# A change to a kernel

A Trainium2 kernel in Tile for eight cores. Each change is traced through the code before it is run; then its result is given, and at the end why.

## The inputs

From the reference program:

~~~python
D_MODEL = 1024
BATCH = 1
SEQ = 2048
DEPTH = 2
GRID_W = 64
CTX_LEN = 256
HEAD_DIM = 64
BLOCK_Q = 128
ROPE_THETA = 10000.0
EPS = 1e-6
NEG_INF = -1e30
A_HEADS = 8
A_KV_HEADS = 2
B_HEADS = 8
NA_ROWS = 8
NA_COLS = 16
C_HEADS = 4
D_HEADS = 8
D_KV_HEADS = 2
D_WINDOW = 128
MIX_EVEN = (A_HEADS + B_HEADS) * HEAD_DIM
MIX_ODD = C_HEADS * 2 * HEAD_DIM + D_HEADS * HEAD_DIM
EVEN_SPLITS = (A_HEADS * HEAD_DIM, A_KV_HEADS * HEAD_DIM, A_KV_HEADS * HEAD_DIM,
               B_HEADS * HEAD_DIM, B_HEADS * HEAD_DIM, B_HEADS * HEAD_DIM, MIX_EVEN)
ODD_SPLITS = (C_HEADS * 2 * HEAD_DIM, C_HEADS * 2 * HEAD_DIM, C_HEADS * 2 * HEAD_DIM,
              D_HEADS * HEAD_DIM, D_KV_HEADS * HEAD_DIM, D_KV_HEADS * HEAD_DIM, MIX_ODD)
IN_EVEN = sum(EVEN_SPLITS)
IN_ODD = sum(ODD_SPLITS)
N_EVEN = (DEPTH + 1) // 2
N_ODD = DEPTH // 2
SCALE = HEAD_DIM ** -0.5
kernel_name = 'hybrid_prefix_dit_block'
_drawn_inputs = setup_float32
def setup_float32(seed: int = 0) -> dict:
    key = jax.random.key(0)
    ks = jax.random.split(key, 17)
    f32 = jnp.float32
    def nrm(k, shape, s):
        return jax.random.normal(k, shape, f32) * s
    return {
        'x': nrm(ks[0], (BATCH, SEQ, D_MODEL), 1.0),
        'c': nrm(ks[1], (BATCH, D_MODEL), 1.0),
        'ctx': nrm(ks[2], (BATCH, CTX_LEN, D_MODEL), 1.0),
        'c_ctx': nrm(ks[3], (D_MODEL,), 1.0),
        'w_mod': nrm(ks[4], (DEPTH, D_MODEL, 3 * D_MODEL), 0.5 * D_MODEL ** -0.5),
        'b_mod': nrm(ks[5], (DEPTH, 3 * D_MODEL), 0.02),
        'w_in_even': nrm(ks[6], (N_EVEN, D_MODEL, IN_EVEN), D_MODEL ** -0.5),
        'w_out_even': nrm(ks[7], (N_EVEN, MIX_EVEN, D_MODEL), MIX_EVEN ** -0.5),
        'a_q_norm': 1.0 + nrm(ks[8], (N_EVEN, HEAD_DIM), 0.02),
        'a_k_norm': 1.0 + nrm(ks[9], (N_EVEN, HEAD_DIM), 0.02),
        'b_rpb': nrm(ks[10], (N_EVEN, B_HEADS, 2 * NA_ROWS - 1, 2 * NA_COLS - 1), 0.1),
        'w_in_odd': nrm(ks[11], (N_ODD, D_MODEL, IN_ODD), D_MODEL ** -0.5),
        'w_out_odd': nrm(ks[12], (N_ODD, MIX_ODD, D_MODEL), MIX_ODD ** -0.5),
        'c_lambda': nrm(ks[13], (N_ODD, 4, HEAD_DIM), 0.1),
        'c_subln': 1.0 + nrm(ks[14], (N_ODD, 2 * HEAD_DIM), 0.02),
        'd_sinks': nrm(ks[15], (N_ODD, D_HEADS), 0.5),
        'final_norm': 1.0 + nrm(ks[16], (D_MODEL,), 0.02),
    }
def setup_float32(seed=0):
    import zlib
    import numpy as np
    out = dict(_drawn_inputs(seed))
    spreads = {}
    factors = {'ctx': 3.459,
     'b_mod': 4.96,
     'a_q_norm': 8.0,
     'a_k_norm': 8.0,
     'b_rpb': 42.059,
     'c_lambda': 8.0,
     'c_subln': 37.469,
     'd_sinks': 64.0,
     'final_norm': 8.107}
    for name, (base, spread) in spreads.items():
        noise = np.random.default_rng([zlib.crc32(name.encode()), seed]).standard_normal(out[name].shape)
        drawn = base * np.exp(spread * noise) if base else spread * noise
        out[name] = jnp.asarray(drawn.astype(out[name].dtype))
    for name, factor in factors.items():
        out[name] = (out[name] * factor).astype(out[name].dtype)
    return out
def setup_inputs():
    return {k: jnp.asarray(v).astype(jnp.bfloat16) for k, v in setup_float32(0).items()}
~~~

## The kernel

This version passes the check below. Parts that the changes do not touch are left out, as marked.

~~~python
import numpy as np
import ml_dtypes
import concourse.bass as bass
from concourse import mybir
from concourse.kernels.custom_comms.mesh import tile_mesh_allgather_device, tile_mesh_alltoall_device
F32, BF = mybir.dt.float32, mybir.dt.bfloat16
AF = mybir.ActivationFunctionType
ALU = mybir.AluOpType
AX = mybir.AxisListType
RG = [list(range(8))]
NT = 288
EPS = 1e-6
LAM0 = 0.8 - 0.6 * float(np.exp(-0.3))
GRP = [(0, 24), (24, 16), (40, 24)]
WIN = [0, 16, 32]
GOFF = [0, 192, 96]
POFF = [0, 128, 96]
VROW = [0, 64, 0]
UB = 644
UA = 868
UC = 580
def input_shard_spec():
    c = ("core_a", "core_b", "hbm")
    return {
        "x": (None, c, None),
        "ctx": (None, c, None),
        "w_mod": (None, None, c),
        "b_mod": (None, c),
        "b_rpb": (None, c, None, None),
    }
def _bf(a):
    return np.ascontiguousarray(a.astype(ml_dtypes.bfloat16))
def _tables():
    p = np.arange(128)
    ident = np.eye(128)
# ... lines 36 to 56 left out
    kr, kc = p // 32, p % 32
# ... lines 58 to 75 left out
    rope = np.zeros((8, 128, 2, NT), np.float32)
# ... lines 77 to 89 left out
def kernel(tc, ins, outs):
# ... lines 91 to 93 left out
    cst_d = nc.inline_tensor(cst_np, name="cst_tab")
    mb_d = nc.inline_tensor(mb_np, name="mb_tab")
# ... lines 96 to 99 left out
    V, S, G, T = nc.vector, nc.scalar, nc.gpsimd, nc.tensor
    import contextlib
    with contextlib.ExitStack() as st:
        P1 = st.enter_context(tc.sbuf_pool(name="p1", bufs=1))
        PW = st.enter_context(tc.sbuf_pool(name="pw", bufs=1))
        P2 = st.enter_context(tc.sbuf_pool(name="p2", bufs=2))
        PP = st.enter_context(tc.sbuf_pool(name="pp", bufs=3))
        PS = st.enter_context(tc.psum_pool(name="ps", bufs=2))
        PC = st.enter_context(tc.psum_pool(name="pc", bufs=2))
        PA = st.enter_context(tc.psum_pool(name="pa", bufs=2))
        st.enter_context(nc.allow_non_contiguous_dma(reason="small loads"))
        st.enter_context(nc.allow_low_precision(reason="bf16 operands"))
        def mm(o, l, r, start, stop):
            return T.matmul(o, lhsT=l, rhs=r, start=start, stop=stop, skip_group_check=True)
        def s_tile():
            return PS.tile([128, 1024], F32, name="s_ps", tag="s")
        def a_tile():
            return PA.tile([128, 512], F32, name="a_ps", tag="a")
        def c_tile():
            return PC.tile([128, 512], F32, name="c_ps", tag="c")
        def jb_tile():
            return PA.tile([128, 512], BF, name="jb_ps", tag="a")
        def wload(src, c0, n, tag):
            t = PW.tile([128, 8, n], BF, name=tag + "_w", tag=tag)
            v = src.rearrange("(k p) n -> p k n", p=128)
            for a in range(0, n, 512):
                b = min(n, a + 512)
                nc.sync.dma_start(out=t[:, :, a:b], in_=v[:, :, c0 + a:c0 + b])
            return t
        cstT = P1.tile([128, cst_np.shape[1]], BF, name="cstT")
        small = P1.tile([22, 128], BF, name="small")
        nc.scalar.dma_start(out=small[0:8, :], in_=ins["c"][0, :].rearrange("(a b) -> a b", a=8))
        nc.scalar.dma_start(out=small[8:16, :], in_=ins["c_ctx"][:].rearrange("(a b) -> a b", a=8))
        nc.scalar.dma_start(out=small[16:22, :], in_=ins["b_mod"][:, :].rearrange("l (j b) -> (l j) b", j=3))
        nc.scalar.dma_start(out=cstT[:], in_=cst_d[:, :])
        wm = [P1.tile([128, 8, 384], BF, name=f"wm{l}", tag=("r0", "r3")[l]) for l in range(2)]
        nc.sync.dma_start(out=wm[0][:], in_=ins["w_mod"][0].rearrange("(k p) n -> p k n", p=128))
        xc = PW.tile([128, 3, 1024], BF, name="xc", tag="x4")
        xin, cin = xc[:, 0:2, :], xc[0:32, 2, :]
        for t in range(2):
            nc.sync.dma_start(out=xin[:, t, :], in_=ins["x"][0, 128 * t:128 * t + 128, :])
        nc.scalar.dma_start(out=cin, in_=ins["ctx"][0])
        we = ins["w_in_even"][0]
        w_akv = wload(we, 512, 256, "wc")
        rope = P1.tile([128, 2, NT], F32, name="rope")
        nc.sync.dma_start(out=rope[:], in_=rope_d[bass.ds(pid, 1)].rearrange("o p a t -> p (o a) t"))
        w_aq = wload(we, 0, 512, "x3b")
        w_bqk = wload(we, 768, 1024, "x1")
        w_bv = wload(we, 1792, 512, "x3a")
        w_z0 = wload(we, 2304, 1024, "x2")
        ident = cstT[:, 0:128]
        blk = cstT[:, 128:256]
        ones = cstT[:, 256:384]
        perm = cstT[:, 384:512]
        selb = cstT[:, 512:640].rearrange("p (t m) -> p t m", t=8)
        seld = cstT[:, 640:978].rearrange("p (t m) -> p t m", t=13)
        trilo = cstT[:, 978:1106]
        triup = cstT[:, 1106:1234]
        eps = P1.tile([128, 1], F32, name="eps")
        G.memset(eps[:], EPS)
        scq = P1.tile([128, 1], F32, name="scq")
        G.memset(scq[0:64, :], 0.125)
        G.memset(scq[64:128, :], 1.0)
        mhalf = P1.tile([128, 8], F32, name="mhalf")
        G.memset(mhalf[:], -0.5)
        S.preload_act_table_set("natural_log_exp_and_others")
        gq = P1.tile([128, 4], F32, name="gq")
        gl = P1.tile([128, 4], BF, name="gl")
        for i, nm in enumerate(("a_q_norm", "a_k_norm")):
            for hf in range(2):
                src = ins[nm][0, :]
                nc.scalar.dma_start(out=gl[64 * hf:64 * hf + 64, 2 * i:2 * i + 1], in_=src.rearrange("(d o) -> d o", o=1))
                for b in range(4):
                    nc.scalar.dma_start(
                        out=gl[64 * hf + 16 * b:64 * hf + 16 * b + 16, 2 * i + 1:2 * i + 2],
                        in_=src[16 * (b ^ 1):16 * (b ^ 1) + 16].rearrange("(d o) -> d o", o=1))
        rp_d = nc.dram_tensor("rp_scratch", [560], BF)
        zr = P1.tile([1, 560], BF, name="zr")
        G.memset(zr[:], 0.0)
        nc.scalar.dma_start(out=zr[0:1, 48:48 + 465], in_=ins["b_rpb"][0, 0].rearrange("a b -> (a b)").unsqueeze(0))
        nc.scalar.dma_start(out=rp_d[:].unsqueeze(0), in_=zr[:])
        rT = P1.tile([128, 12, 32], BF, name="rT")
        for kr in range(4):
            base = rp_d[:]
            ap = bass.AP(base.tensor, 48 + 31 * kr - 16, [[1, 32], [31, 12], [1, 32]])
            nc.scalar.dma_start(out=rT[32 * kr:32 * kr + 32, :, :], in_=ap)
        maskb = P1.tile([128, 7, 256], BF, name="maskb", tag="bia")
        nc.scalar.dma_start(out=maskb[:], in_=mb_d[:, :].rearrange("p (v q) -> p v q", v=7))
        nc.scalar.dma_start(out=wm[1][:], in_=ins["w_mod"][1].rearrange("(k p) n -> p k n", p=128))
        smp = jb_tile()
        T.transpose(smp[:, 0:22], small[:, :], ident[0:22, 0:22])
        cT = P1.tile([128, 22], F32, name="cT")
        V.tensor_copy(out=cT[:], in_=smp[:, 0:22])
        ce = P1.tile([128, 16], F32, name="ce")
        S.activation(out=ce[:], in_=cT[:, 0:16], func=AF.Exp, scale=-1.0)
        V.tensor_scalar(out=ce[:], in0=ce[:], scalar1=1.0, scalar2=None, op0=ALU.add)
        V.reciprocal(out=ce[:], in_=ce[:])
        sc_ = P1.tile([128, 2, 8], BF, name="sc_")
        V.tensor_tensor(out=sc_[:].rearrange("p v k -> p (v k)"), in0=ce[:], in1=cT[:, 0:16], op=ALU.mult)
        mods, modv, sc1 = [], [], []
        for l in range(2):
            m_ = P1.tile([128, 8, 6], F32, name=f"mods{l}")
            mods.append(m_)
            modv.append(m_[:].rearrange("p r (j v) -> p (r j) v", j=3))
            sc1.append(P1.tile([128, 8, 2], F32, name=f"sc1{l}"))
        def modulate(l):
            modm = P1.tile([128, 3, 2], F32, name=f"modm{l}")
            mp = a_tile()
            for j in range(3):
                for k in range(8):
                    mm(mp[:, 2 * j:2 * j + 2], wm[l][:, k, 128 * j:128 * j + 128], sc_[:, :, k], j == 0 and k == 0, k == 7)
            V.tensor_tensor(out=modm[:], in0=mp[:, 0:6].rearrange("p (j v) -> p j v", j=3),
                            in1=cT[:, 16 + 3 * l:19 + 3 * l].unsqueeze(2).to_broadcast([128, 3, 2]), op=ALU.add)
            tile_mesh_allgather_device(tc, mods[l][:], modm[:].rearrange("p a b -> p (a b)"), "R p f -> S p R f", replica_groups=RG)
            V.tensor_scalar(out=sc1[l][:], in0=modv[l][:, 8:16], scalar1=1.0, scalar2=None, op0=ALU.add)
        modulate(0)
        xT = P1.tile([128, 8, NT], BF, name="xT")
# ... lines 217 to 225 left out
        def hmod(u, l):
            h = P1.tile([128, 8, NT], BF, name=f"h{l}", tag="h")
            for k in range(8):
                if k % 2:
                    S.activation(out=h[:, k, 0:256], in_=u[:, k, 0:256], func=AF.Identity, scale=sc1[l][:, k, 0:1], bias=modv[l][:, k, 0:1])
                else:
                    V.tensor_scalar(out=h[:, k, 0:256], in0=u[:, k, 0:256], scalar1=sc1[l][:, k, 0:1], scalar2=modv[l][:, k, 0:1], op0=ALU.mult, op1=ALU.add)
                V.tensor_scalar(out=h[:, k, 256:NT], in0=u[:, k, 256:NT], scalar1=sc1[l][:, k, 1:2], scalar2=modv[l][:, k, 1:2], op0=ALU.mult, op1=ALU.add)
            return h
        def sqk(src, k):
            sq = P2.tile([128, NT], BF, name="sq", tag="sq")
            if k % 2:
                S.activation(out=sq[:], in_=src[:, k, :], func=AF.Square)
            else:
                V.tensor_tensor(out=sq[:], in0=src[:, k, :], in1=src[:, k, :], op=ALU.mult)
            return sq
        def proj(lhs, rhs, n, dst, first=True):
            for k in range(8):
                mm(dst, lhs(k), rhs(k), first and k == 0, k == 7)
        def proj2(w, ca, cb, h, n, dst):
            for k in range(8):
                mm(dst[0:64, 0:n], w[:, k, ca:ca + 64], h[:, k, 0:n], k == 0, k == 7)
                mm(dst[64:128, 0:n], w[:, k, cb:cb + 64], h[:, k, 0:n], k == 0, k == 7)
# ... lines 249 to 252 left out
        rs = P2.tile([128, NT], F32, name="rs", tag="rs")
        S.activation(out=rs[:], in_=ssp[:, 0:NT], func=AF.Ln, scale=1.0 / 1024, bias=eps[:])
        rsb = P2.tile([128, NT], BF, name="rsb", tag="rsb")
        S.activation(out=rsb[:], in_=rs[:], func=AF.Exp, scale=-0.5)
        u0 = P1.tile([128, 8, NT], BF, name="u0", tag="zT")
        for k4 in range(4):
            V.tensor_tensor(out=u0[:, 2 * k4:2 * k4 + 2], in0=xT[:, 2 * k4:2 * k4 + 2], in1=rsb[:].unsqueeze(1).to_broadcast([128, 2, NT]), op=ALU.mult)
        h0 = hmod(u0, 0)
        V.tensor_copy(out=gq[:], in_=gl[:])
        tabs = {}
        tabt = P1.tile([128, 2, 2, NT], F32, name="tabt", tag="tabs")
        for i, (nm, scl) in enumerate((("q", 0.125), ("k", 1.0))):
            tb = tabt[:, i]
            for a in range(2):
                V.tensor_scalar(out=tb[:, a, :], in0=rope[:, a, :], scalar1=gq[:, 2 * i + a:2 * i + a + 1], scalar2=scl, op0=ALU.mult, op1=ALU.mult)
            tabs[nm] = tb
        def normrope(ps, tb):
            sq = P2.tile([128, NT], BF, name="sqn", tag="sq")
            S.activation(out=sq[:], in_=ps, func=AF.Square)
            ss = a_tile()
            mm(ss[:, 0:NT], blk, sq[:], True, True)
            rs = P2.tile([128, NT], F32, name="rsn", tag="rs")
            S.activation(out=rs[:], in_=ss[:, 0:NT], func=AF.Ln, scale=1.0 / 64, bias=eps[:])
            S.activation(out=rs[:], in_=rs[:], func=AF.Exp, scale=-0.5)
            qn = P2.tile([128, NT], BF, name="qn", tag="qn")
            V.tensor_tensor(out=qn[:], in0=ps, in1=rs[:], op=ALU.mult)
            rt = a_tile()
            mm(rt[:, 0:NT], perm, qn[:], True, True)
            t1 = P2.tile([128, NT], F32, name="t1", tag="t1")
            G.tensor_tensor(out=t1[:], in0=qn[:], in1=tb[:, 0, :], op=ALU.mult)
            t2 = P2.tile([128, NT], F32, name="t2", tag="t2")
            V.tensor_tensor(out=t2[:], in0=rt[:, 0:NT], in1=tb[:, 1, :], op=ALU.mult)
            return t1, t2
        aA = P1.tile([128, UA], BF, name="aA", tag="aA")
        G.memset(aA[:, 0:576], 0.0)
# ... lines 288 to 290 left out
        qr = P1.tile([128, 4, NT], BF, name="qr", tag="qr")
        qaug = P1.tile([128, 8, NT], BF, name="qaug", tag="qaug")
        G.memset(qaug[:], 0.0)
        ps = s_tile()
        proj(lambda k: w_akv[:, k, 0:128], lambda k: h0[:, k, :], NT, ps[:, 0:NT])
        pv_ = s_tile()
        for t in range(2):
            proj(lambda k: h0[:, k, 128 * t:128 * t + 128], lambda k: w_akv[:, k, 128:256], 128, pv_[:, 128 * t:128 * t + 128], t == 0)
        proj(lambda k: w_akv[:, k, 128:256], lambda k: h0[:, k, 256:288], 32, pv_[:, 512:544])
        t1, t2 = normrope(ps[:, 0:NT], tabs["k"])
        S.copy(out=aA[:, 576:836].rearrange("p (s e) -> p s e", s=4)[:, :, 0:64], in_=pv_[:, 0:256].rearrange("p (s d) -> p s d", s=4))
        S.copy(out=aA[:, 836:868], in_=pv_[:, 512:544])
        V.tensor_tensor(out=aA[0:64, 0:288], in0=t1[0:64, :], in1=t2[0:64, :], op=ALU.add)
        V.tensor_tensor(out=aA[64:128, 288:576], in0=t1[64:128, :], in1=t2[64:128, :], op=ALU.add)
        rA = P1.tile([128, 8, UA], BF, name="rA", tag="r0")
        tile_mesh_allgather_device(tc, rA[:], aA[:], "R p f -> S p R f", replica_groups=RG)
        for j2 in range(2):
            ps = s_tile()
            for j in range(2):
                proj2(w_aq, 64 * (2 * j2 + j), 256 + 64 * (2 * j2 + j), h0, NT, ps[:, 512 * j:512 * j + 512])
            for jj in range(2):
                j = 2 * j2 + jj
                t1, t2 = normrope(ps[:, 512 * jj:512 * jj + NT], tabs["q"])
                V.tensor_tensor(out=qr[:, j, :], in0=t1[:], in1=t2[:], op=ALU.add)
                G.tensor_copy(out=qaug[0:64, j, :], in_=qr[0:64, j, :])
                G.tensor_copy(out=qaug[64:128, 4 + j, :], in_=qr[64:128, j, :])
        mxn = P1.tile([128, 2, 4, 2], BF, name="mxn")
        def smax(hh):
            for qt in range(2):
                mx = P2.tile([128, 2, 5], F32, name="mx", tag="mx")
                for ch in range(5):
                    pss = s_tile()
                    n = 512 if ch < 4 else 256
                    for s in range(2):
                        r = slice(64 * s, 64 * s + 64)
                        if ch < 4:
                            kk = rA[r, 2 * ch:2 * ch + 2, 288 * s:288 * s + 256]
                        else:
                            kk = rA[r, :, 288 * s + 256:288 * s + 288]
                        mm(pss[:, 512 * s:512 * s + n], qr[r, hh, 128 * qt:128 * qt + 128], kk, True, True)
                    V.reduce_max(out=mx[:, :, ch], in_=pss[:].rearrange("p (s e) -> p s e", s=2)[:, :, 0:n], axis=AX.X)
                    yield
                V.tensor_reduce(out=mxn[:, :, hh, qt], in_=mx[:], axis=AX.X, op=ALU.max, negate=True)
            rp = a_tile()
            for qt in range(2):
                mm(rp[64:65, 128 * qt:128 * qt + 128], mxn[:, 0, hh, qt:qt + 1], ident, qt == 0, True)
                mm(rp[0:1, 128 * qt:128 * qt + 128], mxn[:, 1, hh, qt:qt + 1], ident, qt == 0, True)
            V.tensor_copy(out=qaug[64:65, hh, 0:256], in_=rp[64:65, 0:256])
            V.tensor_copy(out=qaug[0:1, 4 + hh, 0:256], in_=rp[0:1, 0:256])
            yield
        def chain(*gens):
            for g in gens:
                yield from g
        def weave(main, side, ratio):
            due = 0.0
            for _ in main:
                due += ratio
                while due >= 1.0:
                    due -= 1.0
                    next(side, None)
        def drain(g):
            for _ in g:
                pass
        aB = P1.tile([128, 8, UB], BF, name="aB", tag="r2")
        G.memset(aB[:, :, 288:UB], 1.0)
        tB = P1.tile([128, 8, NT], BF, name="tB", tag="r1")
        n2b = P1.tile([16, 1], F32, name="n2b")
        h0w = P1.tile([128, 8, 3, 128], BF, name="h0w", tag="r4")
        rB = PW.tile([128, 8, UB], BF, name="rB", tag="x4")
        def bproj():
            h0t = h0[:, :, 0:256].rearrange("p k (r c) -> p k r c", r=4)
            for w in range(3):
                V.tensor_copy(out=h0w[:, :, w, :].rearrange("p k (r c) -> p k r c", r=4), in_=h0t[:, :, :, WIN[w]:WIN[w] + 32])
            for h in range(0, 8, 2):
                ps = s_tile()
                for u in range(2):
                    proj2(w_bqk, 64 * (h + u), 512 + 64 * (h + u), h0, NT, ps[:, 512 * u:512 * u + 512])
                    yield
                S.activation(out=tB[:, h:h + 2, :], in_=ps[:].rearrange("p (u e) -> p u e", u=2)[:, :, 0:NT], func=AF.Copy, scale=scq[:])
            V.tensor_copy(out=aB[0:64, :, 0:NT], in_=tB[0:64, :, :])
            for w in range(3):
                V.tensor_copy(out=aB[64:128, :, 128 * w:128 * w + 128].rearrange("p h (r c) -> p h r c", r=4),
                              in_=tB[64:128, :, 0:256].rearrange("p h (r c) -> p h r c", r=4)[:, :, :, WIN[w]:WIN[w] + 32])
            V.tensor_copy(out=aB[64:128, :, 384:416], in_=tB[64:128, :, 256:288])
            for w in range(3):
                ps = s_tile()
                proj(lambda k: h0w[:, k, w, :], lambda k: w_bv[:, k, :], 512, ps[:, 0:512])
                S.copy(out=aB[:, :, 416 + 65 * w:416 + 65 * w + 64], in_=ps[:, 0:512].rearrange("p (h d) -> p h d", h=8))
                yield
            vcp = s_tile()
            for h in range(8):
                for k in range(8):
                    mm(vcp[0:64, 32 * h:32 * h + 32], w_bv[:, k, 64 * h:64 * h + 64], h0[:, k, 256:288], h == 0 and k == 0, k == 7)
            S.copy(out=aB[0:64, :, 611:643], in_=vcp[0:64, 0:256].rearrange("p (h q) -> p h q", h=8))
            tile_mesh_alltoall_device(tc, rB[:], aB[:], "R p S f -> S p R f", replica_groups=RG)
            modulate(1)
            yield
        def zgate(wz, h, n, z):
            for m in range(0, 8, 2):
                ps = s_tile()
                for u in range(2):
                    proj(lambda k: wz[:, k, 128 * (m + u):128 * (m + u) + 128], lambda k: h[:, k, 0:n], n, ps[:, 512 * u:512 * u + n])
                    yield
                pv = ps[:].rearrange("p (u e) -> p u e", u=2)[:, :, 0:n]
                th = P2.tile([128, 2, NT], BF, name="th", tag="th")
                S.activation(out=th[:, :, 0:n], in_=pv, func=AF.Tanh, scale=0.5)
                V.scalar_tensor_tensor(out=z[:, m:m + 2, 0:n], in0=th[:, :, 0:n], scalar=1.0, in1=pv, op0=ALU.add, op1=ALU.mult)
        zT = P1.tile([128, 8, NT], BF, name="zT0", tag="zT")
        biasb = maskb
        qs = P1.tile([128, 8, 416], BF, name="qs", tag="r3")
        kxB = P1.tile([128, 8, 32], BF, name="kxB")
        vcB = P1.tile([128, 2, 65], BF, name="vcB")
        sB = P1.tile([128, 8, NT], BF, name="sB", tag="s0")
        yB = P1.tile([128, 8, NT], BF, name="yB", tag="r4")
# ... lines 405 to 411 left out
        def onorm(acc, n, on, dup):
            rc = P2.tile([128, 4], F32, name="rc", tag="rc")
            V.reciprocal(out=rc[:, 0:n], in_=acc[:, :, 64])
            if dup:
                V.tensor_tensor(out=on, in0=acc[:, :, 0:64].unsqueeze(2).to_broadcast([128, n, 2, 64]),
                                in1=rc[:, 0:n].unsqueeze(2).unsqueeze(3).to_broadcast([128, n, 2, 64]), op=ALU.mult)
            else:
                V.tensor_tensor(out=on, in0=acc[:, :, 0:64], in1=rc[:, 0:n].unsqueeze(2).to_broadcast([128, n, 64]), op=ALU.mult)
        def battn():
# ... lines 421 to 425 left out
            for g in range(2):
                tp = jb_tile()
                vct = P2.tile([64, 4, 32], BF, name="vct", tag="vct")
# ... lines 429 to 435 left out
            for i0 in range(0, 8, 2):
# ... lines 437 to 461 left out
                pbt = PW.tile([128, 3, 1024], BF, name="pbt", tag=("x3a", "x3b")[i0 // 2 % 2])
# ... lines 463 to 471 left out
                for u in range(2):
# ... lines 473 to 484 left out
                    on = P2.tile([128, 3, 2, 64], BF, name="on", tag="on")
# ... lines 486 to 497 left out
            pc = PP.tile([128, 1024], BF, name="pc", tag="p")
# ... lines 499 to 504 left out
            on = P2.tile([128, 3, 2, 64], BF, name="on", tag="on")
# ... lines 506 to 512 left out
        vcA = P1.tile([128, 2, 2, 65], BF, name="vcA")
        G.memset(vcA[:], 1.0)
        kxA = P1.tile([128, 2, 8, 32], BF, name="kxA")
        qcx = P1.tile([128, 4, 32], BF, name="qcx")
        yT = P1.tile([128, 8, NT], BF, name="yT0", tag="yT")
        def aprep():
            for g in range(2):
                tp = jb_tile()
                vct = P2.tile([128, 4, 32], BF, name="vctA", tag="vctA")
                V.tensor_copy(out=vct[:], in_=rA[:, 4 * g:4 * g + 4, 836:868])
                T.transpose(tp[:, 0:128], vct[:].rearrange("p a b -> p (a b)"), ident)
                V.tensor_copy(out=vcA[:, g, :, 0:64], in_=tp[:, 0:128].rearrange("p (s d) -> p s d", s=2))
            for s in range(2):
                V.tensor_copy(out=kxA[:, s], in_=rA[:, :, 288 * s + 256:288 * s + 288])
            V.tensor_copy(out=qcx[:], in_=qr[:, :, 256:288])
            yield
        def kA(s, kt):
            if kt < 16:
                return rA[:, kt // 2, 288 * s + 128 * (kt % 2):288 * s + 128 * (kt % 2) + 128]
            return kxA[:, s, 4 * (kt - 16):4 * (kt - 16) + 4, :].rearrange("p a b -> p (a b)")
        def vA(s, kt):
            if kt < 16:
                a = 576 + 130 * (kt % 2) + 65 * s
                return rA[:, kt // 2, a:a + 65]
            return vcA[:, kt - 16, s, :]
        def sweep(s, h0_):
            hd = 4 * s + h0_
            acc = c_tile()
            acc4 = acc[:, 0:260].rearrange("p (i e) -> p i e", i=4)
            for k2 in range(9):
                sp = s_tile()
                for kk in range(2):
                    mm(sp[:, 512 * kk:512 * kk + 512], kA(s, 2 * k2 + kk), qaug[:, hd:hd + 2, 0:256], True, True)
                pt = PP.tile([128, 1024], BF, name="pt", tag="p")
                S.activation(out=pt[:], in_=sp[:], func=AF.Exp)
                for kk in range(2):
                    for i in range(4):
                        mm(acc4[:, i, :], pt[:, 512 * kk + 128 * i:512 * kk + 128 * i + 128], vA(s, 2 * k2 + kk), k2 == 0 and kk == 0 and i == 0, k2 == 8 and kk == 1)
                yield
            on = P2.tile([128, 2, 2, 64], BF, name="onA", tag="on")
            rc = P2.tile([128, 4], F32, name="rc", tag="rc")
            V.reciprocal(out=rc[:], in_=acc4[:, :, 64])
            V.tensor_tensor(out=on[:], in0=acc4[:, :, 0:64].rearrange("p (h t) d -> p t h d", h=2),
                            in1=rc[:].rearrange("p (h t) -> p t h", h=2).unsqueeze(3).to_broadcast([128, 2, 2, 64]), op=ALU.mult)
            tp = jb_tile()
            for qt in range(2):
                T.transpose(tp[:, 128 * qt:128 * qt + 128], on[:, qt].rearrange("p h d -> p (h d)"), ident)
            m = (4 * s + h0_) // 2
            V.scalar_tensor_tensor(out=yT[:, m, 0:256], in0=tp[:, 0:256], scalar=0.5, in1=zT[:, m, 0:256], op0=ALU.mult, op1=ALU.mult)
            yield
        def actx():
            pss = s_tile()
            mcx = P1.tile([128, 2], BF, name="mcx")
            for s in range(2):
                r = slice(64 * s, 64 * s + 64)
                mm(pss[:, 512 * s:512 * s + 256], qcx[r].rearrange("p a b -> p (a b)"), rA[r, :, 288 * s + 256:288 * s + 288], True, True)
            V.tensor_reduce(out=mcx[:], in_=pss[:].rearrange("p (s e) -> p s e", s=2)[:, :, 0:256], axis=AX.X, op=ALU.max, negate=True)
            rp = a_tile()
            mm(rp[64:65, 0:128], mcx[:, 0:1], ident, True, True)
            mm(rp[0:1, 0:128], mcx[:, 1:2], ident, True, True)
            V.tensor_copy(out=qaug[64:65, 0:4, 256:288], in_=rp[64:65, 0:128].rearrange("p (h q) -> p h q", h=4))
            V.tensor_copy(out=qaug[0:1, 4:8, 256:288], in_=rp[0:1, 0:128].rearrange("p (h q) -> p h q", h=4))
            sp = s_tile()
            for s in range(2):
                for g in range(2):
                    mm(sp[:, 256 * s + 128 * g:256 * s + 128 * g + 128], kA(s, 16 + g), qaug[:, 4 * s:4 * s + 4, 256:288], s == 0 and g == 0, True)
            pt = PP.tile([128, 1024], BF, name="pt", tag="p")
            S.activation(out=pt[:, 0:512], in_=sp[:, 0:512], func=AF.Exp)
            acc = a_tile()
            acc2 = acc[:, 0:130].rearrange("p (w e) -> p w e", w=2)
            for s in range(2):
                for g in range(2):
                    mm(acc2[:, s, :], pt[:, 256 * s + 128 * g:256 * s + 128 * g + 128], vA(s, 16 + g), s == 0 and g == 0, g == 1)
            on = P2.tile([128, 3, 2, 64], BF, name="on", tag="on")
            onorm(acc2, 2, on[:, 0:2], True)
            tp = jb_tile()
            for s in range(2):
                T.transpose(tp[:, 128 * s:128 * s + 128], on[:, s].rearrange("p a d -> p (a d)"), ident)
            for s in range(2):
                for par in range(2):
                    r = slice(64 * par, 64 * par + 64)
                    tv = tp[r, 128 * s:128 * s + 128].rearrange("p (t b q) -> p t b q", t=2, b=2)[:, :, par, :]
                    V.scalar_tensor_tensor(out=yT[r, 2 * s:2 * s + 2, 256:288], in0=tv, scalar=0.5, in1=zT[r, 2 * s:2 * s + 2, 256:288], op0=ALU.mult, op1=ALU.mult)
            yield
        mxs = chain(aprep(), smax(0), smax(1), smax(2), smax(3))
        weave(bproj(), mxs, 1.6)
        weave(zgate(w_z0, h0, NT, zT), mxs, 1.6)
        drain_b = battn()
        sw = chain(sweep(0, 0), sweep(1, 0), sweep(0, 2), sweep(1, 2), actx())
        mix = chain(mxs)
        weave(chain(mix), drain_b, 0.5)
        weave(drain_b, sw, 1.0)
        w_o0 = wload(ins["w_out_even"][0], 0, 1024, "x1")
        wo = ins["w_in_odd"][0]
        w_dkv = wload(wo, 2048, 256, "wc")
        w_ckv = wload(wo, 512, 1024, "x2")
        w_dq = wload(wo, 1536, 512, "x3a")
        w_cq = wload(wo, 0, 512, "x3b")
        w_z1 = wload(wo, 2304, 1024, "x4")
        drain(sw)
        for par in range(2):
            r = slice(64 * par, 64 * par + 64)
            V.scalar_tensor_tensor(out=yT[r, 4:8, :], in0=yB[r, :, :].rearrange("p (t b) q -> p t b q", b=2)[:, :, par, :], scalar=0.5, in1=zT[r, 4:8, :], op0=ALU.mult, op1=ALU.mult)
        x1T = xT
        ssn = a_tile()
        for m2 in range(4):
            ps = s_tile()
# ... lines 620 to 628 left out
        rsd = P1.tile([128, 3], F32, name="rsd")
        G.memset(rsd[:], 1.0)
        V.tensor_scalar(out=rsd[:, 0:2], in0=ssn[:, 0:2], scalar1=1.0 / 1024, scalar2=EPS, op0=ALU.mult, op1=ALU.add)
        V.tensor_scalar(out=rsd[0:32, 2:3], in0=ssn[0:32, 2:3], scalar1=1.0 / 1024, scalar2=EPS, op0=ALU.mult, op1=ALU.add)
        G.tensor_tensor(out=rsd[:], in0=rsd[:], in1=mhalf[:, 0:3], op=ALU.pow)
        rbp = a_tile()
        for t in range(3):
            n = 128 if t < 2 else 32
            dg = P2.tile([128, 128], BF, name="dgb", tag="dgb")
            V.tensor_scalar(out=dg[0:n, 0:n], in0=ident[0:n, 0:n], scalar1=rsd[0:n, t:t + 1], scalar2=None, op0=ALU.mult)
            mm(rbp[:, 128 * t:128 * t + n], ones[0:n, :], dg[0:n, 0:n], t == 0, True)
        rsb1 = P2.tile([128, NT], BF, name="rsb1", tag="rsb")
        S.copy(out=rsb1[:], in_=rbp[:, 0:NT])
        u1 = P1.tile([128, 8, NT], BF, name="u1", tag="zT")
# ... lines 643 to 646 left out
        def rope1(ps, n, scl, dst):
            qn = P2.tile([128, NT], BF, name="qn", tag="qn")
            S.activation(out=qn[:, 0:n], in_=ps, func=AF.Copy, scale=scl)
            rt = a_tile()
            mm(rt[:, 0:n], perm, qn[:, 0:n], True, True)
            t1 = P2.tile([128, NT], BF, name="t1b", tag="t1")
            V.tensor_tensor(out=t1[:, 0:n], in0=qn[:, 0:n], in1=ropeb[:, 0, 0:n], op=ALU.mult)
            t2 = P2.tile([128, NT], BF, name="t2b", tag="t2")
            V.tensor_tensor(out=t2[:, 0:n], in0=rt[:, 0:n], in1=rope[:, 1, 0:n], op=ALU.mult)
            V.tensor_tensor(out=dst, in0=t1[:, 0:n], in1=t2[:, 0:n], op=ALU.add)
        ropeb = P1.tile([128, 1, NT], BF, name="ropeb")
        G.tensor_copy(out=ropeb[:, 0, :], in_=rope[:, 0, :])
        aD = P1.tile([128, UC], BF, name="aD")
        G.memset(aD[:, 288:UC], 1.0)
        aCt = P1.tile([128, 4, UC], BF, name="aCt", tag="tabs")
        aC = [aCt[:, h] for h in range(4)]
        rD = P1.tile([128, 8, UC], BF, name="rD", tag="r4")
        rC = [P1.tile([128, 8, UC], BF, name=f"rC{h}", tag=f"r{h}") for h in range(4)]
        for h in range(4):
            G.memset(aC[h][:, 288:UC], 1.0)
        ps = s_tile()
# ... lines 668 to 687 left out
        qd = P1.tile([128, 4, 256], BF, name="qd", tag="qr")
        qc = P1.tile([128, 4, 256], BF, name="qc")
# ... lines 690 to 695 left out
        zT1 = P1.tile([128, 8, NT], BF, name="zT1", tag="zT")
        drain(zgate(w_z1, h1, 256, zT1))
        x1n = P1.tile([128, 2, 1024], BF, name="x1n", tag="s0")
# ... lines 699 to 704 left out
        ones32 = P1.tile([128, 128], F32, name="ones32")
        G.memset(ones32[:], 1.0)
        id32 = P1.tile([128, 128], F32, name="id32")
        G.tensor_copy(out=id32[:], in_=ident)
        gb = P1.tile([128, 1024], BF, name="gb", tag="bia")
        for m4 in range(2):
            gp = a_tile()
            for m in range(4):
                dg = P2.tile([128, 128], F32, name="dg", tag="dg")
# ... lines 714 to 719 left out
        fnb = P1.tile([128, 1024], BF, name="fnb", tag="aA")
        nc.sync.dma_start(out=fnb[:], in_=ins["final_norm"][:].partition_broadcast(128))
        sbl = P1.tile([128, 1], BF, name="sbl")
        nc.sync.dma_start(out=sbl[:], in_=ins["c_subln"][0, :].rearrange("(d o) -> d o", o=1))
        sublc = P1.tile([128, 1], F32, name="sublc")
        V.tensor_scalar(out=sublc[:], in0=sbl[:], scalar1=0.5 * (1.0 - LAM0), scalar2=None, op0=ALU.mult)
        lv = P1.tile([128, 4, 64], BF, name="lv")
        nc.sync.dma_start(out=lv[:].rearrange("p a b -> p (a b)"), in_=ins["c_lambda"][0].rearrange("a b -> (a b)").partition_broadcast(128))
        lp = P1.tile([128, 2, 64], F32, name="lp")
        V.tensor_tensor(out=lp[:], in0=lv[:, 0::2, :], in1=lv[:, 1::2, :], op=ALU.mult)
        ls = P1.tile([128, 2], F32, name="ls")
        V.reduce_sum(out=ls[:], in_=lp[:], axis=AX.X)
        S.activation(out=ls[:], in_=ls[:], func=AF.Exp)
        lam = P1.tile([128, 1], F32, name="lam")
        V.scalar_tensor_tensor(out=lam[:], in0=ls[:, 0:1], scalar=LAM0, in1=ls[:, 1:2], op0=ALU.add, op1=ALU.subtract)
        skb = P1.tile([128, 8], BF, name="skb")
        nc.sync.dma_start(out=skb[:], in_=ins["d_sinks"][0, :].partition_broadcast(128))
        skm = P1.tile([128, 8], F32, name="skm")
        V.tensor_scalar(out=skm[:], in0=skb[:], scalar1=60.0, scalar2=None, op0=ALU.min)
        ske = P1.tile([128, 8], F32, name="ske")
        S.activation(out=ske[:], in_=skm[:], func=AF.Exp)
        skf = P1.tile([128, 8], F32, name="skf")
        V.tensor_scalar(out=skf[:], in0=skb[:], scalar1=60.0, scalar2=60.0, op0=ALU.max, op1=ALU.subtract)
        S.activation(out=skf[:], in_=skf[:], func=AF.Exp, scale=-1.0)
        edg = P1.tile([128, 2], F32, name="edg")
        nc.sync.dma_start(out=edg[:], in_=edge_d[bass.ds(pid, 1), :].rearrange("o e -> (o e)").partition_broadcast(128))
        mke = P1.tile([128, 2, 128], BF, name="mke")
        V.tensor_scalar(out=mke[:, 0, :], in0=trilo, scalar1=edg[:, 0:1], scalar2=None, op0=ALU.mult)
        V.tensor_scalar(out=mke[:, 1, :], in0=triup, scalar1=edg[:, 1:2], scalar2=None, op0=ALU.mult)
        kD = P1.tile([128, 4, 128], BF, name="kD")
        vD = P1.tile([128, 6, 130], BF, name="vD")
        prv = nc.vector.snap((pidv + 7) % 8)
        nxt = nc.vector.snap((pidv + 1) % 8)
        V.tensor_copy(out=kD[:, 0, :], in_=rD[:, bass.ds(prv, 1), 128:256].squeeze(1))
        V.tensor_copy(out=kD[:, 1:3, :], in_=aD[:, 0:256].rearrange("p (t q) -> p t q", t=2))
        V.tensor_copy(out=kD[:, 3, :], in_=rD[:, bass.ds(nxt, 1), 0:128].squeeze(1))
        V.tensor_copy(out=vD[:, 0, :], in_=rD[:, bass.ds(prv, 1), 418:548].squeeze(1))
        V.tensor_copy(out=vD[:, 1:3, :], in_=aD[:, 288:548].rearrange("p (t q) -> p t q", t=2))
        V.tensor_copy(out=vD[:, 3, :], in_=rD[:, bass.ds(nxt, 1), 288:418].squeeze(1))
        kxD = P1.tile([128, 8, 32], BF, name="kxD")
        V.tensor_copy(out=kxD[:], in_=rD[:, :, 256:288])
        G.memset(vD[:, 4:6, :], 1.0)
        for g in range(2):
            tp = jb_tile()
            vct = P2.tile([128, 4, 32], BF, name="vctD", tag="vctA")
# ... lines 765 to 767 left out
        yT1 = P1.tile([128, 8, NT], BF, name="yT1", tag="yT")
        for b in range(2):
            accs = [c_tile(), c_tile()]
            for z in range(5):
# ... lines 772 to 776 left out
                pt = PP.tile([128, 1024], BF, name="ptd", tag="p")
# ... lines 778 to 789 left out
            on = P2.tile([128, 8, 64], BF, name="onD", tag="on")
            rc = P2.tile([128, 8], F32, name="rcd", tag="rcd")
# ... lines 792 to 803 left out
        vcC = P1.tile([128, 4, 2, 129], BF, name="vcC")
        G.memset(vcC[:], 1.0)
        kxC = PW.tile([128, 4, 256], BF, name="kxC", tag="wc")
        for h in range(4):
            V.tensor_copy(out=kxC[:, h, :].rearrange("p (a b) -> p a b", a=8), in_=rC[h][:, :, 256:288])
            for g in range(2):
                tp = jb_tile()
                vct = P2.tile([128, 4, 32], BF, name="vctC", tag="vctA")
# ... lines 812 to 814 left out
        def csweep(qt, h):
            rc_ = rC[h]
            acc = c_tile()
            for k0 in range(0, 18, 4):
# ... lines 819 to 826 left out
                pt = PP.tile([128, 1024], BF, name="ptc", tag="p")
# ... lines 828 to 834 left out
            rr = P2.tile([128, 2], F32, name="rr", tag="rr")
            V.reciprocal(out=rr[:], in_=acc[:, 0:258].rearrange("p (m e) -> p m e", m=2)[:, :, 128])
            V.tensor_scalar(out=rr[:, 1:2], in0=rr[:, 1:2], scalar1=lam[:], scalar2=None, op0=ALU.mult)
            yc = P2.tile([128, 128], F32, name="yc", tag="yc")
            o1 = P2.tile([128, 128], F32, name="o1", tag="o1")
            ssq = P2.tile([128, 1], F32, name="ssq", tag="ssq")
# ... lines 841 to 845 left out
            yn = P2.tile([128, 128], BF, name="yn", tag="yn")
# ... lines 847 to 850 left out
        fo = P1.tile([128, 2, 1024], BF, name="fo", tag="qaug")
        fr = [PW.tile([128, 8, 1024], BF, name=f"fr{t}", tag=("x2", "x4")[t]) for t in range(2)]
        ov = out[0].rearrange("(r t p) d -> t p r d", r=8, t=2)
        def finish(t):
            x2 = PW.tile([128, 1024], F32, name="x2", tag=("x3a", "x3b")[t])
            sq2 = P2.tile([128, 2], F32, name="sq2", tag="sq2")
            junk = P2.tile([128, 512], BF, name="junk", tag="rs")
# ... lines 858 to 862 left out
            r2 = P2.tile([128, 1], F32, name="r2", tag="r2")
# ... lines 864 to 874 left out
~~~

## The check

Each version is built for the chip and then run in the instruction-level simulator with its race detector on. The run must end, and the outputs must be finite and agree with the reference within bounds. A version can fail by a data race, a semaphore race, a deadlock, NaN or inf, wrong values, a read of memory that it has not written, or a refusal by the build. The simulator fills memory that was never written with NaN and refuses most reads of bytes that still belong to an earlier tile. Tile gives a tile its slot at its first write; tiles of one tag take their slots in the order in which the code first writes them, while other ready work may be reordered; a deadlock over slots is found when the kernel is built.

## Change 1, to the kernel above

~~~diff
--- before.py
+++ after.py
@@ -105,8 +105,7 @@
         P2 = st.enter_context(tc.sbuf_pool(name="p2", bufs=2))
         PP = st.enter_context(tc.sbuf_pool(name="pp", bufs=3))
         PS = st.enter_context(tc.psum_pool(name="ps", bufs=2))
-        PC = st.enter_context(tc.psum_pool(name="pc", bufs=2))
-        PA = st.enter_context(tc.psum_pool(name="pa", bufs=2))
+        PA = st.enter_context(tc.psum_pool(name="pa", bufs=4))
         st.enter_context(nc.allow_non_contiguous_dma(reason="small loads"))
         st.enter_context(nc.allow_low_precision(reason="bf16 operands"))
         def mm(o, l, r, start, stop):
@@ -116,7 +115,7 @@
         def a_tile():
             return PA.tile([128, 512], F32, name="a_ps", tag="a")
         def c_tile():
-            return PC.tile([128, 512], F32, name="c_ps", tag="c")
+            return PA.tile([128, 512], F32, name="c_ps", tag="a")
         def jb_tile():
             return PA.tile([128, 512], BF, name="jb_ps", tag="a")
         def wload(src, c0, n, tag):
@@ -126,19 +125,22 @@
                 b = min(n, a + 512)
                 nc.sync.dma_start(out=t[:, :, a:b], in_=v[:, :, c0 + a:c0 + b])
             return t
+        def dup(ap):
+            return bass.AP(ap.tensor, ap.offset, [[0, 1], [0, 2], [1, 64]])
         cstT = P1.tile([128, cst_np.shape[1]], BF, name="cstT")
-        small = P1.tile([22, 128], BF, name="small")
-        nc.scalar.dma_start(out=small[0:8, :], in_=ins["c"][0, :].rearrange("(a b) -> a b", a=8))
-        nc.scalar.dma_start(out=small[8:16, :], in_=ins["c_ctx"][:].rearrange("(a b) -> a b", a=8))
-        nc.scalar.dma_start(out=small[16:22, :], in_=ins["b_mod"][:, :].rearrange("l (j b) -> (l j) b", j=3))
-        nc.scalar.dma_start(out=cstT[:], in_=cst_d[:, :])
+        small = P1.tile([24, 128], BF, name="small")
+        nc.sync.dma_start(out=small[0:8, :], in_=ins["c"][0, :].rearrange("(a b) -> a b", a=8))
+        nc.sync.dma_start(out=small[8:16, :], in_=ins["c_ctx"][:].rearrange("(a b) -> a b", a=8))
+        nc.sync.dma_start(out=cstT[:], in_=cst_d[:, :])
+        nc.sync.dma_start(out=small[16:22, :], in_=ins["b_mod"][:, :].rearrange("l (j b) -> (l j) b", j=3))
         wm = [P1.tile([128, 8, 384], BF, name=f"wm{l}", tag=("r0", "r3")[l]) for l in range(2)]
         nc.sync.dma_start(out=wm[0][:], in_=ins["w_mod"][0].rearrange("(k p) n -> p k n", p=128))
         xc = PW.tile([128, 3, 1024], BF, name="xc", tag="x4")
         xin, cin = xc[:, 0:2, :], xc[0:32, 2, :]
-        for t in range(2):
-            nc.sync.dma_start(out=xin[:, t, :], in_=ins["x"][0, 128 * t:128 * t + 128, :])
-        nc.scalar.dma_start(out=cin, in_=ins["ctx"][0])
+        nc.sync.dma_start(out=xin, in_=ins["x"][0].rearrange("(t p) d -> p t d", t=2))
+        nc.sync.dma_start(out=cin, in_=ins["ctx"][0])
+        for i, nm in enumerate(("a_q_norm", "a_k_norm")):
+            nc.sync.dma_start(out=small[22 + i:23 + i, :].rearrange("o (a b) -> o a b", a=2), in_=dup(ins[nm][0, :]))
         we = ins["w_in_even"][0]
         w_akv = wload(we, 512, 256, "wc")
         rope = P1.tile([128, 2, NT], F32, name="rope")
@@ -146,7 +148,6 @@
         w_aq = wload(we, 0, 512, "x3b")
         w_bqk = wload(we, 768, 1024, "x1")
         w_bv = wload(we, 1792, 512, "x3a")
-        w_z0 = wload(we, 2304, 1024, "x2")
         ident = cstT[:, 0:128]
         blk = cstT[:, 128:256]
         ones = cstT[:, 256:384]
@@ -163,33 +164,27 @@
         mhalf = P1.tile([128, 8], F32, name="mhalf")
         G.memset(mhalf[:], -0.5)
         S.preload_act_table_set("natural_log_exp_and_others")
-        gq = P1.tile([128, 4], F32, name="gq")
-        gl = P1.tile([128, 4], BF, name="gl")
-        for i, nm in enumerate(("a_q_norm", "a_k_norm")):
-            for hf in range(2):
-                src = ins[nm][0, :]
-                nc.scalar.dma_start(out=gl[64 * hf:64 * hf + 64, 2 * i:2 * i + 1], in_=src.rearrange("(d o) -> d o", o=1))
-                for b in range(4):
-                    nc.scalar.dma_start(
-                        out=gl[64 * hf + 16 * b:64 * hf + 16 * b + 16, 2 * i + 1:2 * i + 2],
-                        in_=src[16 * (b ^ 1):16 * (b ^ 1) + 16].rearrange("(d o) -> d o", o=1))
         rp_d = nc.dram_tensor("rp_scratch", [560], BF)
         zr = P1.tile([1, 560], BF, name="zr")
         G.memset(zr[:], 0.0)
-        nc.scalar.dma_start(out=zr[0:1, 48:48 + 465], in_=ins["b_rpb"][0, 0].rearrange("a b -> (a b)").unsqueeze(0))
-        nc.scalar.dma_start(out=rp_d[:].unsqueeze(0), in_=zr[:])
+        nc.sync.dma_start(out=zr[0:1, 48:48 + 465], in_=ins["b_rpb"][0, 0].rearrange("a b -> (a b)").unsqueeze(0))
+        nc.sync.dma_start(out=rp_d[:].unsqueeze(0), in_=zr[:])
         rT = P1.tile([128, 12, 32], BF, name="rT")
         for kr in range(4):
             base = rp_d[:]
             ap = bass.AP(base.tensor, 48 + 31 * kr - 16, [[1, 32], [31, 12], [1, 32]])
-            nc.scalar.dma_start(out=rT[32 * kr:32 * kr + 32, :, :], in_=ap)
+            nc.sync.dma_start(out=rT[32 * kr:32 * kr + 32, :, :], in_=ap)
         maskb = P1.tile([128, 7, 256], BF, name="maskb", tag="bia")
-        nc.scalar.dma_start(out=maskb[:], in_=mb_d[:, :].rearrange("p (v q) -> p v q", v=7))
-        nc.scalar.dma_start(out=wm[1][:], in_=ins["w_mod"][1].rearrange("(k p) n -> p k n", p=128))
+        nc.sync.dma_start(out=maskb[:], in_=mb_d[:, :].rearrange("p (v q) -> p v q", v=7))
+        w_z0 = wload(we, 2304, 1024, "x2")
+        nc.sync.dma_start(out=wm[1][:], in_=ins["w_mod"][1].rearrange("(k p) n -> p k n", p=128))
         smp = jb_tile()
-        T.transpose(smp[:, 0:22], small[:, :], ident[0:22, 0:22])
-        cT = P1.tile([128, 22], F32, name="cT")
-        V.tensor_copy(out=cT[:], in_=smp[:, 0:22])
+        T.transpose(smp[:, 0:24], small[:, :], ident[0:24, 0:24])
+        cT = P1.tile([128, 24], F32, name="cT")
+        V.tensor_copy(out=cT[:], in_=smp[:, 0:24])
+        gq = P1.tile([128, 2], F32, name="gq")
+        G.tensor_scalar(out=gq[:, 0:1], in0=cT[:, 22:23], scalar1=0.125, scalar2=None, op0=ALU.mult)
+        G.tensor_copy(out=gq[:, 1:2], in_=cT[:, 23:24])
         ce = P1.tile([128, 16], F32, name="ce")
         S.activation(out=ce[:], in_=cT[:, 0:16], func=AF.Exp, scale=-1.0)
         V.tensor_scalar(out=ce[:], in0=ce[:], scalar1=1.0, scalar2=None, op0=ALU.add)
@@ -258,15 +253,7 @@
         for k4 in range(4):
             V.tensor_tensor(out=u0[:, 2 * k4:2 * k4 + 2], in0=xT[:, 2 * k4:2 * k4 + 2], in1=rsb[:].unsqueeze(1).to_broadcast([128, 2, NT]), op=ALU.mult)
         h0 = hmod(u0, 0)
-        V.tensor_copy(out=gq[:], in_=gl[:])
-        tabs = {}
-        tabt = P1.tile([128, 2, 2, NT], F32, name="tabt", tag="tabs")
-        for i, (nm, scl) in enumerate((("q", 0.125), ("k", 1.0))):
-            tb = tabt[:, i]
-            for a in range(2):
-                V.tensor_scalar(out=tb[:, a, :], in0=rope[:, a, :], scalar1=gq[:, 2 * i + a:2 * i + a + 1], scalar2=scl, op0=ALU.mult, op1=ALU.mult)
-            tabs[nm] = tb
-        def normrope(ps, tb):
+        def normrope(ps, g):
             sq = P2.tile([128, NT], BF, name="sqn", tag="sq")
             S.activation(out=sq[:], in_=ps, func=AF.Square)
             ss = a_tile()
@@ -275,13 +262,13 @@
             S.activation(out=rs[:], in_=ss[:, 0:NT], func=AF.Ln, scale=1.0 / 64, bias=eps[:])
             S.activation(out=rs[:], in_=rs[:], func=AF.Exp, scale=-0.5)
             qn = P2.tile([128, NT], BF, name="qn", tag="qn")
-            V.tensor_tensor(out=qn[:], in0=ps, in1=rs[:], op=ALU.mult)
+            V.scalar_tensor_tensor(out=qn[:], in0=ps, scalar=gq[:, g:g + 1], in1=rs[:], op0=ALU.mult, op1=ALU.mult)
             rt = a_tile()
             mm(rt[:, 0:NT], perm, qn[:], True, True)
             t1 = P2.tile([128, NT], F32, name="t1", tag="t1")
-            G.tensor_tensor(out=t1[:], in0=qn[:], in1=tb[:, 0, :], op=ALU.mult)
+            G.tensor_tensor(out=t1[:], in0=qn[:], in1=rope[:, 0, :], op=ALU.mult)
             t2 = P2.tile([128, NT], F32, name="t2", tag="t2")
-            V.tensor_tensor(out=t2[:], in0=rt[:, 0:NT], in1=tb[:, 1, :], op=ALU.mult)
+            V.tensor_tensor(out=t2[:], in0=rt[:, 0:NT], in1=rope[:, 1, :], op=ALU.mult)
             return t1, t2
         aA = P1.tile([128, UA], BF, name="aA", tag="aA")
         G.memset(aA[:, 0:576], 0.0)
@@ -297,7 +284,7 @@
         for t in range(2):
             proj(lambda k: h0[:, k, 128 * t:128 * t + 128], lambda k: w_akv[:, k, 128:256], 128, pv_[:, 128 * t:128 * t + 128], t == 0)
         proj(lambda k: w_akv[:, k, 128:256], lambda k: h0[:, k, 256:288], 32, pv_[:, 512:544])
-        t1, t2 = normrope(ps[:, 0:NT], tabs["k"])
+        t1, t2 = normrope(ps[:, 0:NT], 1)
         S.copy(out=aA[:, 576:836].rearrange("p (s e) -> p s e", s=4)[:, :, 0:64], in_=pv_[:, 0:256].rearrange("p (s d) -> p s d", s=4))
         S.copy(out=aA[:, 836:868], in_=pv_[:, 512:544])
         V.tensor_tensor(out=aA[0:64, 0:288], in0=t1[0:64, :], in1=t2[0:64, :], op=ALU.add)
@@ -310,7 +297,7 @@
                 proj2(w_aq, 64 * (2 * j2 + j), 256 + 64 * (2 * j2 + j), h0, NT, ps[:, 512 * j:512 * j + 512])
             for jj in range(2):
                 j = 2 * j2 + jj
-                t1, t2 = normrope(ps[:, 512 * jj:512 * jj + NT], tabs["q"])
+                t1, t2 = normrope(ps[:, 512 * jj:512 * jj + NT], 0)
                 V.tensor_tensor(out=qr[:, j, :], in0=t1[:], in1=t2[:], op=ALU.add)
                 G.tensor_copy(out=qaug[0:64, j, :], in_=qr[0:64, j, :])
                 G.tensor_copy(out=qaug[64:128, 4 + j, :], in_=qr[64:128, j, :])
@@ -319,16 +306,17 @@
             for qt in range(2):
                 mx = P2.tile([128, 2, 5], F32, name="mx", tag="mx")
                 for ch in range(5):
-                    pss = s_tile()
                     n = 512 if ch < 4 else 256
+                    pss = [a_tile(), a_tile()]
                     for s in range(2):
                         r = slice(64 * s, 64 * s + 64)
                         if ch < 4:
                             kk = rA[r, 2 * ch:2 * ch + 2, 288 * s:288 * s + 256]
                         else:
                             kk = rA[r, :, 288 * s + 256:288 * s + 288]
-                        mm(pss[:, 512 * s:512 * s + n], qr[r, hh, 128 * qt:128 * qt + 128], kk, True, True)
-                    V.reduce_max(out=mx[:, :, ch], in_=pss[:].rearrange("p (s e) -> p s e", s=2)[:, :, 0:n], axis=AX.X)
+                        mm(pss[s][:, 0:n], qr[r, hh, 128 * qt:128 * qt + 128], kk, True, True)
+                    for s in range(2):
+                        V.reduce_max(out=mx[:, s, ch:ch + 1], in_=pss[s][:, 0:n], axis=AX.X)
                     yield
                 V.tensor_reduce(out=mxn[:, :, hh, qt], in_=mx[:], axis=AX.X, op=ALU.max, negate=True)
             rp = a_tile()
@@ -341,6 +329,14 @@
         def chain(*gens):
             for g in gens:
                 yield from g
+        def both(*gens):
+            gens = list(gens)
+            while gens:
+                for g in list(gens):
+                    try:
+                        yield next(g)
+                    except StopIteration:
+                        gens.remove(g)
         def weave(main, side, ratio):
             due = 0.0
             for _ in main:
@@ -348,6 +344,7 @@
                 while due >= 1.0:
                     due -= 1.0
                     next(side, None)
+            drain(side)
         def drain(g):
             for _ in g:
                 pass
@@ -594,14 +591,12 @@
                     tv = tp[r, 128 * s:128 * s + 128].rearrange("p (t b q) -> p t b q", t=2, b=2)[:, :, par, :]
                     V.scalar_tensor_tensor(out=yT[r, 2 * s:2 * s + 2, 256:288], in0=tv, scalar=0.5, in1=zT[r, 2 * s:2 * s + 2, 256:288], op0=ALU.mult, op1=ALU.mult)
             yield
-        mxs = chain(aprep(), smax(0), smax(1), smax(2), smax(3))
-        weave(bproj(), mxs, 1.6)
-        weave(zgate(w_z0, h0, NT, zT), mxs, 1.6)
-        drain_b = battn()
-        sw = chain(sweep(0, 0), sweep(1, 0), sweep(0, 2), sweep(1, 2), actx())
-        mix = chain(mxs)
-        weave(chain(mix), drain_b, 0.5)
-        weave(drain_b, sw, 1.0)
+        zg = zgate(w_z0, h0, NT, zT)
+        weave(bproj(), chain(smax(0), smax(1)), 1.8)
+        sw1 = chain(aprep(), sweep(0, 0), sweep(1, 0))
+        weave(sw1, both(zg, chain(smax(2), smax(3))), 2.0)
+        sw2 = chain(sweep(0, 2), sweep(1, 2), actx())
+        weave(battn(), sw2, 1.0)
         w_o0 = wload(ins["w_out_even"][0], 0, 1024, "x1")
         wo = ins["w_in_odd"][0]
         w_dkv = wload(wo, 2048, 256, "wc")
@@ -609,7 +604,6 @@
         w_dq = wload(wo, 1536, 512, "x3a")
         w_cq = wload(wo, 0, 512, "x3b")
         w_z1 = wload(wo, 2304, 1024, "x4")
-        drain(sw)
         for par in range(2):
             r = slice(64 * par, 64 * par + 64)
             V.scalar_tensor_tensor(out=yT[r, 4:8, :], in0=yB[r, :, :].rearrange("p (t b) q -> p t b q", b=2)[:, :, par, :], scalar=0.5, in1=zT[r, 4:8, :], op0=ALU.mult, op1=ALU.mult)
~~~

### Trace

**1. Hunks in order.**
- Pools: `PC` goes and `PA` gets `bufs=4`. `c_tile` now draws tag "a".
- `dup` is new. `small` grows to 24 rows. Loads move from the scalar queue to sync, and rows 22 and 23 get the norm gains.
- `x` loads in one DMA. `w_z0` loads later.
- `gl` and its small loads go. `gq` becomes [128,2], computed from `cT`.
- `tabt` (tag "tabs") goes. `normrope` takes a gain index and multiplies the gain into `qn`.
- `smax` uses two `a_tile` banks in place of one `s_tile`.
- `both` is new, and `weave` drains its side.
- The layer-0 schedule is rewritten, and `drain(sw)` goes.

**2. PSUM total.** `PS` has 2 slots of 1024 × 4 = 4096 bytes, which is 4 banks. `PA` has 4 slots of one bank, and the bf16 `jb_tile` is padded to one. The sum is 8 banks of 8, as before with 4 + 2 + 2.

**3. `small` and its transpose.** Who writes rows 0–23? `c` writes 0–7, `c_ctx` 8–15, `b_mod` 16–21, and `small[22 + i:23 + i, :]` writes 22 and 23. The source from `dup` is `[[0, 1], [0, 2], [1, 64]]`, shape [1,2,64]. The destination row of 128 is viewed as [1,2,64], so the shapes agree. The repeat is on the source only; the Trainium skill's DMA page allows a source to repeat and forbids it only for a destination. `T.transpose(smp[:, 0:24], small[:, :], ident[0:24, 0:24])` then has K = 24, with bf16 in and out, an even count and unit step. All 24 columns of `cT` are written before `gq` reads 22 and 23. `modulate` still reads columns 16–21.

**4. Engine rules for the gain.** `G.tensor_scalar` and `G.tensor_copy` read `cT` and write `gq`, both SBUF, so GpSimd stays out of PSUM. In `V.scalar_tensor_tensor(out=qn[:], in0=ps, scalar=gq[:, g:g + 1], in1=rs[:]...)` only `in0` is PSUM; `rs` and the fp32 pointer scalar are SBUF at partition 0. The operands are legal.

**5. Is the algebra the same?** Formerly t1 = qn·(cos·g[d]·scl) and t2 = perm(qn)·(sin·g[d with block b^1]·scl). Now qn already holds g[d]·scl, and `perm` carries the swapped partition's gain along with the value. The old `gl` loads, `src[16 * (b ^ 1):...]`, name that same swap. Any sign sits in `perm` or `rope` and is untouched. Index 0 is q with 0.125, index 1 is k with 1. `dup` repeats 64 gains over both 64-row halves, as `hf` did. Only one bf16 rounding moves. `rope` is loaded in full and not overwritten in the printed code.

**6. Moved loads.** Could the `rT` reads overtake the `rp_d` write on one queue? The Trainium skill states that a queue does not order dependent DMAs; a completion wait is needed. The write names `rp_d[:]`, the reads use `base.tensor` of that tensor, and the dependence is one that Tile tracks by tensor access; the pair of accesses is unchanged and only the issuing engine differs. `zr` is zeroed first by `G.memset`, whose wait now sits on sync. No load placed earlier on sync waits for a later one, since `x2` and `r3` are at their first tiles. For `x`, `"(t p) d -> p t d"` gives [128,2,1024], matching `xin`; partition is dim 0.

**7. `smax`.** For ch = 0 the tiles are two banks. s = 0 uses rows 0–63 and s = 1 rows 64–127, so the two row tiles write different banks. `mx[:, s, ch:ch + 1]` is [128,1] from [128,512]; at ch = 4 n is 256, from 8 × 32. All ten entries of `mx` are written before `tensor_reduce`.

**8. Does `sweep` read `qaug` before the maxima are in it?** `weave(bproj(), chain(smax(0), smax(1)), 1.8)` ends with `drain(side)`. So rows 64 of heads 0,1 and row 0 of heads 4,5 are written. `sweep(0,0)` reads heads 0:2 and `sweep(1,0)` heads 4:6. `smax(2)` and `smax(3)` are drained at the end of the second weave, before `sweep(0,2)` and `sweep(1,2)` read 2:4 and 6:8. `aprep` is the first step of `sw1`, so `kxA`, `vcA` and `qcx` precede every use.

**9. Does `sweep` read `zT` before `zgate` writes it?** Each step of `sw1` makes two side calls, and `both` alternates, so `zg` advances once per step. Call 1 projects u = 0, call 2 u = 1, call 3 writes `z[:, 0:2]`; calls 5 and 7 write the next pairs, and call 9 writes `z[:, 6:8]` and ends. Its StopIteration is caught and `smax` yields in the same call. `aprep` is step 1, the nine k2 trips are steps 2–10, and the read of `zT[:, 0]` is in step 11. By then `zg` has had its ninth call. `sweep(1,0)` reads `zT[:, 2]` at step 21. `actx` and the `yB` product come later still. The order closes, with two steps to spare.

**10. Slots of tag "a".** Can a held accumulator starve the pool? In `sw1`, `acc` is held over nine trips while each `smax` step takes two tiles and the tail takes `rp`. That is 1 + 2 live, and the two are freed by their `reduce_max` within the same step. The tail of `sweep` reads `acc` and takes `tp`, again at most 4. The release of `acc` needs only "s" and "p" tiles, none of tag "a". In the D block two accumulators plus short-lived tiles now have four slots, where two were apart. For `battn` and `csweep` the lines are partly left out; their former limits of 2 and 2 sum to the same 4, though the shared first-write order there is not visible.

**11. Slots of tag "s".** A `zgate` tile lives over two sweep trips while `sp` takes the other slot. If the next `sp` had to wait for it, the `Tanh` and product that free it need no later "s" tile, so that ready work can go first. `smax` no longer competes here.

**12. Remaining names and tags.** `weave` calls `drain`, defined before any weave runs. The `dup` parameter of `onorm` merely shadows the new function. "tabs" now holds only `aCt`. `w_z0` is read out before `w_ckv` reuses "x2". `wm[1]` is read by `modulate(1)` in `bproj` before `qs` takes "r3". `weave(battn(), sw2, 1.0)` drains `sw2`, replacing `drain(sw)`. SBUF use shrinks.

**13. Weighing.** No printed line yields a fault. The riskiest new access is the `zT[:, m, 0:256]` read at the end of `sweep(0,0)`, closed by the alternation in `both` at ratio 2.0. What remains is the merged "a" tag inside the omitted lines, a possible slot deadlock. The forecast is a pass.

Verdict before the run: it passes the check (chance of passing: 80 in 100).

### Result

The version passed the check.

## Why change 1 passed

A near version produced NaN or inf:

~~~text
concourse.bass_interp.WorkerFailure: Worker process crashed during simulation: 1 (exit code 1), 2 (exit code 1), 3 (exit code 1), 4 (exit code 1), 5 (exit code 1), 6 (exit code 1), 7 (exit code 1), 8 (exit code 1)
Worker 1 raised bass_rust.NonfiniteError: dt.float32@s_ps_988_set:[[1024, 128], [1, 1024]]_acted has 5288 nonfinite elements, 4.034423828125%
(The other workers' errors are in this exception's `raised`, and on stderr.)
~~~

From that version to this one:

~~~diff
--- before.py
+++ after.py
@@ -330,4 +330,12 @@
             for g in gens:
                 yield from g
+        def both(*gens):
+            gens = list(gens)
+            while gens:
+                for g in list(gens):
+                    try:
+                        yield next(g)
+                    except StopIteration:
+                        gens.remove(g)
         def weave(main, side, ratio):
             due = 0.0
@@ -337,4 +345,5 @@
                     due -= 1.0
                     next(side, None)
+            drain(side)
         def drain(g):
             for _ in g:
@@ -586,6 +595,5 @@
         weave(bproj(), chain(smax(0), smax(1)), 1.8)
         sw1 = chain(aprep(), sweep(0, 0), sweep(1, 0))
-        weave(sw1, chain(smax(2), smax(3), zg), 1.5)
-        drain(zg)
+        weave(sw1, both(zg, chain(smax(2), smax(3))), 2.0)
         sw2 = chain(sweep(0, 2), sweep(1, 2), actx())
         weave(battn(), sw2, 1.0)
@@ -597,5 +605,4 @@
         w_cq = wload(wo, 0, 512, "x3b")
         w_z1 = wload(wo, 2304, 1024, "x4")
-        drain(sw2)
         for par in range(2):
             r = slice(64 * par, 64 * par + 64)
~~~

The weakest place is the softmax shift for `sweep(0, 0)`, which exponentiates scores of `qaug` heads 0 and 1. `bproj` yields 8 + 3 + 1 = 12 times, so ratio 1.8 gives floor(21.6) = 21 side calls. `smax(0)` and `smax(1)` yield 11 times each, 22 together, and the copies of `rp` into `qaug` run just before each eleventh yield. The 22nd call is therefore needed, and only `drain(side)` in `weave` makes it.

Without that line, the near version discarded the generator. `qaug[64:65, 1, 0:256]` and `qaug[0:1, 5, 0:256]` kept the zeros of `G.memset(qaug[:], 0.0)`, so `Exp` ran without the maximum subtracted. Its message fits: a 128 × 1024 `s_ps` tile, activated, with 5288 of 131072 elements nonfinite, 4.03%. Overflow in `sweep(0, 0)` is likely; the message does not name the head.

The near version also put `zg` behind `smax(2)` and `smax(3)`: 15 side calls preceded the first `zT` read, none reaching `zg`. `both` at ratio 2.0 closes that; its separate failure is not run.

The kernel before the change carried leftover `mxs` into later weaves and `mix`, exhausting it before any sweep. The deciding rule, from the code: every maximum must be written before its sweep.

On a chip. No chip run of this version is shown, and a pass in the simulator leaves that open.

The trace in hindsight. The forecast was right. Step 8 decided it by naming `drain(side)`, though without counting 21 calls against 22; step 9 closed the `zT` order.

Step 8, "are drained at the end of the second weave": `both` yields 30 times and `sw1` offers 42 calls, so `smax(2)` and `smax(3)` finish by step 15; that drain finds nothing left.

Step 10, "needs only "s" and "p" tiles, none of tag "a"": releasing `acc` also needs `rc` and `on`. Reusing an `on` slot waits for earlier transposes into `tp`, a tag "a" tile, so the chain is longer than stated.

The pass settles the doubt over the merged tag in `battn` and `csweep`, which rested on left-out lines.

To carry over. When generators are interleaved by a ratio, count the producer's yields against the calls it gets, including the code before its last yield, and check that any remainder is run before the first consumer.
